# A change to a kernel

A Trainium2 kernel in raw Bass. Each change is traced through the code before it is run; then its result is given, and at the end why.

## The inputs

From the reference program:

~~~python
D_MODEL = 1024
BATCH = 1
SEQ = 1024
DEPTH = 2
D_MIX = D_MODEL
HEAD_DIM = 64
D_M = D_MIX // 4
M_HEADS = D_M // HEAD_DIM
M_CHUNK = 64
D_A = D_MIX // 4
A_HEADS = D_A // HEAD_DIM
IDX_HEADS = 4
IDX_DIM = 64
TOPK_MAX = 256
Q_BLOCK = 128
D_S = D_MIX // 2
S_HEADS = D_S // HEAD_DIM
S_GROUPS = 2
S_STATE = 128
S_CONV = 4
S_CHUNK = 64
CONV_DIM = D_S + 2 * S_GROUPS * S_STATE
ROPE_THETA = 500000.0
ROPE_DIM = HEAD_DIM // 4
D_FF = -(-8 * D_MODEL // (3 * 256)) * 256
EPS = 1e-6
N_IN = (4 * D_M + 2 * M_HEADS) + (3 * D_A + IDX_HEADS * IDX_DIM + IDX_DIM + IDX_HEADS) + (D_S + CONV_DIM + S_HEADS)
kernel_name = "hymba_style_mlstm_dsa_ssd_hybrid"
_drawn_inputs = setup_inputs
def setup_inputs(seed: int = 0) -> dict:
    key = jax.random.key(seed)
    ks = jax.random.split(key, 18)
    f32 = jnp.float32
    nrm = lambda k, shape, s: jax.random.normal(k, shape, f32) * s
    x = jax.random.normal(ks[0], (BATCH, SEQ, D_MODEL), f32)
    positions = jnp.broadcast_to(jnp.arange(SEQ, dtype=jnp.int32), (BATCH, SEQ))
    norm_w = 1.0 + nrm(ks[1], (DEPTH, 4, D_MODEL), 0.02)
    w_in = nrm(ks[2], (DEPTH, D_MODEL, N_IN), D_MODEL ** -0.5)
    i_bias = nrm(ks[3], (DEPTH, M_HEADS), 0.1)
    f_bias = jax.random.uniform(ks[4], (DEPTH, M_HEADS), f32, 3.0, 6.0)
    mlstm_gate_bias = jnp.concatenate([i_bias, f_bias], axis=-1)
    mlstm_norm_w = 1.0 + nrm(ks[5], (DEPTH, D_M), 0.02)
    conv_w = nrm(ks[6], (DEPTH, S_CONV, CONV_DIM), S_CONV ** -0.5)
    conv_b = nrm(ks[7], (DEPTH, CONV_DIM), 0.02)
    dt0 = jnp.exp(jax.random.uniform(ks[8], (DEPTH, S_HEADS), f32, math.log(1e-3), math.log(1e-1)))
    dt_bias = dt0 + jnp.log(-jnp.expm1(-dt0))
    a_log = jnp.log(jax.random.uniform(ks[9], (DEPTH, S_HEADS), f32, 1.0, 16.0))
    d_skip = 1.0 + nrm(ks[10], (DEPTH, S_HEADS), 0.1)
    ssd_norm_w = 1.0 + nrm(ks[11], (DEPTH, D_S), 0.02)
    w_out = nrm(ks[12], (DEPTH, D_MIX, D_MODEL), D_MIX ** -0.5)
    w_gate = nrm(ks[13], (DEPTH, D_MODEL, D_FF), D_MODEL ** -0.5)
    w_up = nrm(ks[14], (DEPTH, D_MODEL, D_FF), D_MODEL ** -0.5)
    w_down = nrm(ks[15], (DEPTH, D_FF, D_MODEL), D_FF ** -0.5)
    return {"x": x, "positions": positions, "norm_w": norm_w, "w_in": w_in,
            "mlstm_gate_bias": mlstm_gate_bias, "mlstm_norm_w": mlstm_norm_w,
            "conv_w": conv_w, "conv_b": conv_b, "dt_bias": dt_bias, "a_log": a_log,
            "d_skip": d_skip, "ssd_norm_w": ssd_norm_w, "w_out": w_out,
            "w_gate": w_gate, "w_up": w_up, "w_down": w_down}
def setup_inputs(seed=0):
    import zlib
    import numpy as np
    out = dict(_drawn_inputs(seed))
    spreads = {}
    factors = {}
    for name, (base, spread) in spreads.items():
        noise = np.random.default_rng([zlib.crc32(name.encode()), seed]).standard_normal(out[name].shape)
        drawn = base * np.exp(spread * noise) if base else spread * noise
        out[name] = __import__('jax').numpy.asarray(drawn.astype(out[name].dtype))
    for name, factor in factors.items():
        out[name] = (out[name] * factor).astype(out[name].dtype)
    return out
~~~

## The kernel

This version passes the check below. Parts that the changes do not touch are left out, as marked.

~~~python
from contextlib import ExitStack
import numpy as np
import concourse.bass as bass
from concourse import mybir
F32 = mybir.dt.float32
F32R = mybir.dt.float32r
F16 = mybir.dt.float16
BF16 = mybir.dt.bfloat16
U8 = mybir.dt.uint8
I32 = mybir.dt.int32
ACT = mybir.ActivationFunctionType
ALU = mybir.AluOpType
AX = mybir.AxisListType
P = 128
D = 1024
S = 1024
DEPTH = 2
KT = D // P
NT = S // P
PLACES = 4
ROWS = 2
HALF = 512
# ... lines 23 to 27 left out
DFF = 2816
FB = DFF // 256
# ... lines 30 to 44 left out
U_XBC, U_SZ, U_MO, U_MQ, U_MK, U_MV = 10, 18, 22, 24, 26, 28
# ... lines 46 to 54 left out
N_FORMS = 14 + 18 * (FB - 1) + 4
# ... lines 56 to 61 left out
        self.sem, self.per_layer = sem, per_layer
# ... lines 63 to 87 left out
def build(nc, x, positions, norm_w, w_in, gate_b, m_norm_w, conv_w, conv_b, dt_bias, a_log, d_skip, s_norm_w,
# ... lines 89 to 93 left out
    with ctx:
        def sb(name, shape, dt=F32, stack=ctx):
            return stack.enter_context(nc.sbuf_tensor(name, shape, dt))
        signals = {}
        def sig(name, per_layer):
            if name not in signals:
                signals[name] = Signal(ctx.enter_context(nc.semaphore(name)), per_layer)
            return signals[name]
        ps = ctx.enter_context(nc.psum_tensor("ps", [P, 8, HALF], F32))
# ... lines 103 to 109 left out
        KB = 1024
        act_hi = [at(32 * KB * h, f"act_hi{h}", [P, KT, HALF], F32R) for h in range(2)]
        act_lo = [at(32 * KB * h + 16 * KB, f"act_lo{h}", [P, KT, HALF], F32R) for h in range(2)]
        RAW, SPLIT, CONST = 64 * KB, 72 * KB, 88 * KB
# ... lines 114 to 127 left out
        def after(name, shape, dt=F32):
# ... lines 129 to 202 left out
        ring_hi = [at(a, f"ring_hi{i}", [P, HALF], F32R) for i, (a, b) in enumerate(ring_at)]
        ring_lo = [at(b, f"ring_lo{i}", [P, HALF], F32R) for i, (a, b) in enumerate(ring_at)]
        ring_sum = [at(b, f"ring_sum{i}", [P, HALF]) for i, (a, b) in enumerate(ring_at)]
        ff_raw = [at(DOWN0, "ff_raw0", [P, 2 * D]), at(RAW, "ff_raw1", [P, 2 * D])]
        gate_t = at(SPLIT, "gate_t", [P, 2, S])
        up_t = at(SPLIT + 8 * KB, "up_t", [P, 2, S])
# ... lines 209 to 270 left out
        f_in = [sig("f_in0", 16 * (FB + FB // 2 + 1)), sig("f_in1", 16 * (FB + FB // 2))]
        f_sum = sig("f_sum", 5 * 2 * FB)
        f_hi = sig("f_hi", N_FORMS)
        f_lo = sig("f_lo", N_FORMS)
        f_done = sig("f_done", N_FORMS)
        def pair(raw_t):
            return raw_t[:, :].rearrange("p (k n) -> p k n", n=2 * P)
        def weight_part(raw_t, k_half, unit):
            return pair(raw_t)[:, 4 * k_half:4 * k_half + 4, unit * P:(unit + 1) * P]
        WEIGHT_SUM = {1: ((0, 1), (1, 1), ALU.subtract), 2: ((0, 0), (1, 1), ALU.add), 3: ((1, 0), (0, 0), ALU.subtract),
                      4: ((1, 0), (1, 1), ALU.add), 6: ((0, 0), (0, 1), ALU.add)}
        WEIGHT_PART = {0: (1, 1), 5: (0, 0)}
# ... lines 283 to 285 left out
        SUMMED = {1: 1, 2: 2, 3: 3, 4: 4, 6: 5}
        PRODUCT_BANK = (0, 1, 2, 3, 0, 1, 2)
        DRAINED = {1: 2, 2: 4, 3: 6, 4: 7, 5: 9, 6: 10}
        FIRST = -7
        PIECES = ((0, 1), (0, 0), (1, 0), (1, 1))
# ... lines 291 to 330 left out
        def first_hi(act, L, u):
            if u == 0:
                act.wait_ge(*sm_in(L, 64))
                src = smw[:, :, :].rearrange("p k n -> p (k n)")
            else:
                act.wait_ge(*raw_in[u % 2](L, raw_wait(u)))
                src = raw[u % 2][:, :]
            act.activation(whi[u % 2][:, :], src, ACT.Copy).then_inc(w_hi.sem, 1)
        def first_lo(pool, L, u):
            pool.wait_ge(*w_hi(L, u + 1))
            src = smw[:, :, :].rearrange("p k n -> p (k n)") if u == 0 else raw[u % 2][:, :]
# ... lines 342 to 367 left out
        def layer(L):
# ... lines 369 to 515 left out
            def a_scalar(act):
# ... lines 517 to 565 left out
                def conv_taps(u):
# ... lines 567 to 572 left out
                    for k in range(4):
                        act.activation(tap[k][:, :], stage[u % 2][:, k:k + S], ACT.Identity,
                                       bias=convc[:, u - U_XBC, 4:5] if k == 3 else 0.0,
                                       scale=convc[:, u - U_XBC, k:k + 1]).then_inc(taps.sem, 1)
# ... lines 577 to 639 left out
                def gate_rows():
# ... lines 641 to 643 left out
                    act.activation(arow[0:SH, :], bank[0:SH, :], ACT.Copy).then_inc(aux_free[s].sem, 1)
# ... lines 645 to 669 left out
                if L == 0:
                    act.wait_ge(rot_step.sem, 8)
                    act.activation(sinf[:, :], ang, ACT.Sin).then_inc(rot_act.sem, 1)
                    act.activation(half_sin, ang, ACT.Sin, scale=0.5).then_inc(rot_act.sem, 1)
# ... lines 674 to 737 left out
            def a_tensor(pe):
                def quarter(u, q):
# ... lines 740 to 822 left out
                else:
                    pe.wait_ge(*y_add(L - 1, 2 + NT * FB - 1))
# ... lines 825 to 944 left out
            def a_vector(v):
                def angles():
# ... lines 947 to 953 left out
                    v.tensor_scalar(turns, turns, 12582912.0, None, ALU.subtract).then_inc(rot_step.sem, 1)
# ... lines 955 to 1017 left out
                def gate_maxima():
# ... lines 1019 to 1024 left out
                    v.drain()
                    then(v.tensor_tensor(dec_row, mpl[:, 0:NT], mpl[:, NT:2 * NT], ALU.subtract))
                def gate_decays():
# ... lines 1028 to 1034 left out
                    v.drain()
# ... lines 1036 to 1052 left out
                for m in range(NT * AH):
# ... lines 1054 to 1056 left out
                    src = tap[m % 2][:, 0:width[c]]
                    if h == 0:
                        v.tensor_scalar(sc, src, iwc[:, c, 0:1], None, ALU.mult).then_inc(acc.sem, 1)
# ... lines 1060 to 1099 left out
                def lo_rows(c):
                    v.wait_ge(*c_hi(L, c + 1))
                    v.tensor_tensor(lo_tile(c, 2, 4), ps[:, 6 + c % 2, 256:512].rearrange("p (k n) -> p k n", n=P),
                                    hi_tile(c, 2, 4).bitcast(F32), ALU.subtract).then_inc(c_lo.sem, 1)
# ... lines 1104 to 1118 left out
                def count(op):
                    for c in blocks:
                        v.tensor_scalar(tie(c), of(c), at(kth, c), 0.0, op, ALU.add, accum_out=at(held, c))
                    v.drain()
                FIRST = 32 - EARLY + 1
                v.memset(kth[:, :], 0.0)
                v.drain()
# ... lines 1126 to 1128 left out
                v.drain()
                v.tensor_scalar(bits, short, 1 << 30, None, ALU.bitwise_xor)
                v.drain()
                for b in range(30, -1, -1):
# ... lines 1133 to 1137 left out
                    v.drain()
# ... lines 1139 to 1143 left out
                    v.drain()
# ... lines 1145 to 1148 left out
                v.drain()
                def choose(c, part):
                    sc, eq, nth = of(c), tie(c), order[:, 0:width[c]]
                    v.drain()
# ... lines 1153 to 1158 left out
                    if part == 3:
                        v.scalar_tensor_tensor(out=sc, in0=sc, scalar=at(kth, c), in1=eq, op0=ALU.is_gt, op1=ALU.add)
                        v.drain()
                        v.tensor_scalar(sc, sc, 1.0, -NEG, ALU.subtract, ALU.mult).then_inc(selected.sem, 1)
# ... lines 1163 to 1223 left out
            x_out = [sig(f"x_out{s}", 16 * NT // 2) for s in range(2)]
# ... lines 1225 to 1231 left out
            d_hi = sig("d_hi", NT)
# ... lines 1233 to 1247 left out
                return form_sum[i] if i in TOKEN_SUM else normed_q[TOKEN_PART[i][0]][TOKEN_PART[i][1]]
            def token_hi(act, i, cols):
                act.activation(form_hi[i][:, :, cols], token_form(i)[:, :, cols], ACT.Copy).then_inc(t_hi.sem, 1)
            def token_lo(engine, i, cols, done):
# ... lines 1252 to 1278 stand in the diff
                    pe.wait_ge(*d_hi(L, t - 1))
                for j in range(KT):
                    mm = pe.transpose(tiles(turn_bank(t))[:, j], mixn[t % 2][:, j * P:(j + 1) * P], ident[:, :])
                mm.then_inc(d_turn.sem, 1)
            def stats(act, done, at_count, src, junk, s):
                act.activation(junk, src, ACT.Square, accum_out=small[:, s:s + 1]).then_inc(done.sem, 1)
                act.wait_ge(*done(L, at_count + 1))
                act.activation(small[:, s + 1:s + 2], small[:, s:s + 1], ACT.Ln, bias=EPS, scale=1.0 / D).then_inc(done.sem, 1)
                act.wait_ge(*done(L, at_count + 2))
                act.activation(small[:, s + 2:s + 3], small[:, s + 1:s + 2], ACT.Exp, scale=-0.5).then_inc(done.sem, 1)
# ... lines 1289 to 1295 left out
            def b_sync(sp):
# ... lines 1297 to 1304 left out
                def x_tile(t):
                    if t >= 2:
                        sp.wait_ge(*x_out[t % 2](L, 16 * (t // 2)))
# ... lines 1308 to 1324 left out
                sp.dma_start(nrow[0][:, :], row(L, norm_w)[:, 1].broadcast_to([P, D])).then_inc(d_par.sem, 16)
                sp.dma_start(nrow[1][:, :], row(L, norm_w)[:, 2].broadcast_to([P, D])).then_inc(d_par.sem, 16)
# ... lines 1327 to 1331 left out
                sp.dma_start(pair(ff_raw[0]), row(L, wg_v)[0, :, :, 0:2 * P]).then_inc(f_in[0].sem, 16)
                sp.wait_ge(*wo_lo_v(L, KT - WO_POOL))
                sp.dma_start(pair(ff_raw[1]), row(L, wu_v)[0, :, :, 0:2 * P]).then_inc(f_in[1].sem, 16)
                for t in range(NT):
                    sp.wait_ge(*d_x(L, t + 1))
                    sp.dma_start(xmid[t * P:(t + 1) * P, :], xres[t % 2][:, :]).then_inc(x_out[t % 2].sem, 16)
                    if t + 2 < NT:
                        x_tile(t + 2)
                for s in range(2):
                    sp.wait_ge(*x_out[s](L, 16 * NT // 2))
                    sp.sem_inc(sp_end.sem, 1)
            def b_gpsimd(pool):
# ... lines 1344 to 1347 left out
                def w_out_lo(i):
                    k = WO_ORDER[i]
                    pool.wait_ge(*wo_hi(L, i + 1))
                    pool.tensor_tensor(wolo[k][:, :], wo_raw(k), wohi[k][:, :].bitcast(F32), ALU.subtract).then_inc(wo_lo_p.sem, 1)
# ... lines 1352 to 1534 left out
            def b_scalar(act):
                act.preload_act_table_set("natural_log_exp_and_others")
                def rows(c, b):
                    s = c % ROWS
                    dst, src = ((rw[s][:, 0:4], tiles(bank(0))), (rw[s][:, 4:8], tiles(bank(1))), (rw[s][:, 8:12], tiles(bank(0))),
# ... lines 1540 to 1543 left out
                    act.activation(dst, src, ACT.Copy).then_inc(rowed.sem, 1)
# ... lines 1545 to 1560 left out
                def finish_m(c):
# ... lines 1562 to 1565 left out
                    act.activation(small[:, M_RS:M_RS + MH], small[:, M_RS:M_RS + MH], ACT.Exp, scale=-0.5).then_inc(m_stat.sem, 1)
                def finish_s(c):
# ... lines 1568 to 1579 left out
                    act.activation(small[:, S_RS:S_RS + SG], small[:, S_RS:S_RS + SG], ACT.Exp, scale=-0.5).then_inc(s_stat.sem, 1)
# ... lines 1581 to 1585 left out
                def to_hi_m(c):
                    act.wait_ge(*gated(L, c + 1))
                    act.activation(hi_tile(c, 0, 2), catf[:, :, :], ACT.Copy).then_inc(hi_m.sem, 1)
                def to_hi_s(c, b=2):
                    act.wait_ge(*cat_s(L, c + 1))
                    act.activation(hi_tile(c, 4, 8), tiles(bank(b)), ACT.Copy).then_inc(hi_s.sem, 1)
                def w_out_scale(n):
                    k = SCALED[n]
                    act.wait_ge(*wo_in[k](L, 16))
                    act.activation(wo_raw(k), wo_raw(k), ACT.Identity, bias=0.0, scale=wnorm[:, k:k + 1]).then_inc(wo_scaled.sem, 1)
                def w_out_hi(i):
# ... lines 1597 to 1603 left out
                    act.activation(wohi[k][:, :], wo_raw(k), ACT.Copy).then_inc(wo_hi.sem, 1)
# ... lines 1605 to 1639 left out
                def untransposed(t):
# ... lines 1641 to 1644 left out
                    ins.then_inc(d_hi.sem, 1)
                for t in range(NT):
# ... lines 1647 to 1659 left out
                    if t == 5:
                        act.wait_ge(*d_hi(L, 4))
                        token_hi(act, 1, EVERY)
                        first_form_hi(act, 0)
# ... lines 1664 to 1671 stand in the diff
                untransposed(NT - 1)
                act.wait_ge(*t_sum(L, 4))
# ... lines 1674 to 1683 stand in the diff
            def b_vector(v):
                col = lambda k, n, w: small[:, k:k + n].rearrange("p (h e) -> p h e", e=1).broadcast_to([P, n, w])
                def m_then(c, n, ins):
                    ins.then_inc(m_v.sem, 1)
# ... lines 1688 to 1769 left out
                for i in range(WO_POOL, KT):
                    k = WO_ORDER[i]
                    v.wait_ge(*wo_hi(L, i + 1))
                    v.tensor_tensor(wolo[k][:, :], wo_raw(k), wohi[k][:, :].bitcast(F32), ALU.subtract).then_inc(wo_lo_v.sem, 1)
                v.wait_ge(*d_par(L, 32))
                for t in range(NT):
                    s = t % 2
                    if t == NT - 1:
                        v.wait_ge(*d_mm(L, NT))
                        v.wait_ge(*d_hi(L, NT - 1))
# ... lines 1780 to 1788 left out
                    v.wait_ge(*d_s2(L, 3 * t + 3))
                    v.scalar_tensor_tensor(out=mixn[s][:, :], in0=xres[s][:, :], scalar=small[:, 8 * s + 6:8 * s + 7],
                                           in1=nrow[1][:, :], op0=ALU.mult, op1=ALU.mult).then_inc(d_xn.sem, 1)
                    if t == 5:
# ... lines 1793 to 1806 stand in the diff
                token_sum(v, 4, LAST)
                lo(2, LAST, 6)
# ... lines 1809 to 1843 stand in the diff
                    sp.dma_start(engine_dst, src).then_inc(f_in[s].sem, 16)
                def load_gate(k, f_needed, s):
                    load(pair(ff_raw[s]), f_needed, row(L, wg_v)[0, :, :, cols_of(k)], s)
                def load_up(k, f_needed, s):
                    load(pair(ff_raw[s]), f_needed, row(L, wu_v)[0, :, :, cols_of(k)], s)
                def load_down(k, f_needed, s):
                    load(ff_raw[s][:, :].rearrange("p (j n) -> p j n", n=D), f_needed,
                         row(L, w_down)[0, cols_of(k), :].rearrange("(j p) n -> p j n", p=P), s)
# ... lines 1852 to 1863 stand in the diff
                    if t == 0:
                        sp.wait_ge(*f_done(L, end + 3))
                    if t == 4:
                        sp.wait_ge(*f_done(L, end + 5))
                        sp.dma_start(nrow_e[0][:, :], row(L, norm_w)[:, 3].broadcast_to([P, D])).then_inc(e_par.sem, 16)
                        if N < DEPTH:
                            sp.dma_start(nrow_e[1][:, :], row(N, norm_w)[:, 0].broadcast_to([P, D])).then_inc(n1_in.sem, 16)
                    sp.dma_start(resid[t], xmid[t * P:(t + 1) * P, :]).then_inc(e_in[t % 2].sem, 16)
# ... lines 1872 to 1878 left out
                for s in range(2):
                    sp.wait_ge(*e_out[s](L, 16 * NT // 2))
                    sp.sem_inc(e_end.sem, 1)
            def e_gpsimd(pool):
                def form_lo_part(i, f, slot, place):
                    pool.wait_ge(*f_hi(L, f + 1))
                    src = flat_form(ring_sum[slot]) if i in WEIGHT_SUM else weight_part(ff_raw[place[0]], *WEIGHT_PART[i])
                    pool.tensor_tensor(flat_form(ring_lo[slot]), src, flat_form(ring_hi[slot]).bitcast(F32), ALU.subtract)\
                        .then_inc(f_lo.sem, 1)
                def down_lo(q, f, slot, place):
                    pool.wait_ge(*f_hi(L, f + 1))
                    pool.tensor_tensor(ring_lo[slot][:, :], down_part(ff_raw[place[0]], q), ring_hi[slot][:, :].bitcast(F32), ALU.subtract)\
                        .then_inc(f_lo.sem, 1)
                def hid_lo(k, n):
                    pool.wait_ge(*h_hi(L, 4 * k + n + 1))
# ... lines 1894 to 1900 stand in the diff
                    form_lo_part(2, f0 + 9, 3, gate_place(i, p))
                    form_lo_part(3, f0 + 10, 4, gate_place(i, p))
                    hid_lo(k, 1)
                    form_lo_part(4, f0 + 11, 5, gate_place(i, p))
                    hid_lo(k, 2)
                    form_lo_part(5, f0 + 12, 0, gate_place(i, p))
                    form_lo_part(6, f0 + 13, 1, gate_place(i, p))
                    hid_lo(k, 3)
                    for q in range(4):
                        down_lo(q, f0 + 14 + q, 2 + q, down_place(i, p))
                    for j in range(6):
                        form_lo_part(j, f0 + 18 + j, j, next_place(i, p))
                pool.wait_ge(*t_hi(L, 4))
                token_lo(pool, 3, EARLIER, t_lo_p)
                if N < DEPTH:
# ... lines 1916 to 1930 stand in the diff
                    for p in range(2):
                        turn_of(2 * i + p, i, p)
                k, f0 = FB - 1, cycle(FB - 1)
                form_lo_part(6, f0 + 6, 0, (1, 0))
# ... lines 1935 to 1943 left out
                for t in range(NT):
                    pool.wait_ge(*e_yn(L, t + 1))
                    pool.wait_ge(*e_in[t % 2](L, 16 * (NT // 2)))
                    pool.tensor_tensor(resid[t], resid[t], yacc[t][:, :], ALU.add).then_inc(e_x.sem, 1)
                    if N < DEPTH and t in (2, 3):
                        first_lo(pool, N, t - 2)
# ... lines 1950 to 1956 stand in the diff
                        act.wait_ge(*f_done(L, f - 5))
                        src = weight_part(ff_raw[place[0]], *WEIGHT_PART[i])
                    act.activation(flat_form(ring_hi[slot]), src, ACT.Copy).then_inc(f_hi.sem, 1)
                def down_hi(q, f, slot, place):
# ... lines 1961 to 1972 stand in the diff
                    if n == 0 and not (isinstance(k, int) and k == 0):
# ... lines 1974 to 1986 stand in the diff
                    form_hi_part(2, f0 + 9, 3, r, gate_place(i, p))
                    form_hi_part(3, f0 + 10, 4, r, gate_place(i, p))
                    hid_hi(k, 1)
                    form_hi_part(4, f0 + 11, 5, r, gate_place(i, p))
# ... lines 1991 to 1997 stand in the diff
                    down_hi(1, f0 + 15, 3, down_place(i, p))
                    gate(k + 1, 0)
                    down_hi(2, f0 + 16, 4, down_place(i, p))
                    down_hi(3, f0 + 17, 5, down_place(i, p))
                    form_hi_part(0, f0 + 18, 0, r + 1, next_place(i, p))
                    gate(k + 1, 1)
                    form_hi_part(1, f0 + 19, 1, r + 1, next_place(i, p))
                    gate(k + 1, 2)
# ... lines 2006 to 2025 stand in the diff
                    for p in range(2):
                        turn_of(2 * i + p, i, p)
                k, f0 = FB - 1, cycle(FB - 1)
                up_products(k, f0)
                form_hi_part(6, f0 + 6, 0, up_item(k), (1, 0))
# ... lines 2031 to 2037 left out
                def stat_y(t):
                    act.wait_ge(*y_add(L, 2 + NT * (FB - 1) + t + 1))
                    if t >= 4:
                        act.wait_ge(*e_yn(L, t - 3))
                    stats(act, e_stat, 3 * t, yacc[t][:, :], square[:, :], STAT_Y + 3 * (t % 4))
                def stat_x(t):
                    act.wait_ge(*e_x(L, t + 1))
                    if t >= 4:
                        act.wait_ge(*a_xn(N, t - 3))
                    norm_stat(act, N, t, resid[t], square[:, :], STAT_X + 3 * (t % 4))
                for step in range(NT + 3):
# ... lines 2049 to 2052 left out
                    if N < DEPTH and 2 <= step < NT + 2:
                        stat_x(step - 2)
                    if N < DEPTH and step >= 3:
                        norm_hi(act, N, step - 3)
                    if step < NT:
                        stat_y(step)
# ... lines 2059 to 2081 stand in the diff
                        s, n, bank = aux(("norm", t))
                        if n >= 1:
                            pe.wait_ge(*aux_free[s](N, n))
                        else:
                            pe.wait_ge(*m_drain(L, 10 * 2 * FB))
                        pe.wait_ge(*a_xn(N, t + 1))
# ... lines 2088 to 2091 left out
                    for t in range(NT):
                        if t % (NT // 2) == 0:
                            pe.wait_ge(*h_lo(L, 4 * k + 2 + 4 * t // NT))
# ... lines 2095 to 2102 left out
                                                   start=(j == 0 and m == 0), stop=(j == 1 and m == 2))
                        mm.then_inc(y_ps.sem, 1)
                        if turning and t >= 3:
                            turn_next(t - 3)
# ... lines 2107 to 2113 stand in the diff
                    down(k, f0 + 14, (2, 3, 4, 5), turn_bank)
                pe.wait_ge(*t_lo_p(L, 2))
# ... lines 2116 to 2128 stand in the diff
                    for p in range(2):
                        turn_of(2 * i + p)
                k, f0 = FB - 1, cycle(FB - 1)
                for i in range(7):
                    product(i, f0 + i, i % 6, up_item(k))
                pe.wait_ge(*m_drain(L, 10 * (2 * FB - 1) + DRAINED[5]))
                down(k, f0 + 7, (1, 2, 3, 4), last_bank, N < DEPTH)
            def e_vector(v):
                def form_sum_part(i, f, slot, place):
                    v.wait_ge(*f_in[place[0]](L, 16 * place[1]))
                    v.wait_ge(*f_done(L, f - 5))
# ... lines 2140 to 2172 stand in the diff
                    v.tensor_tensor(piece(up_t, n), piece(up_t, n), piece(gate_t, n), ALU.mult).then_inc(hidden.sem, 1)
                def add_tile(k, t, place):
                    v.wait_ge(*y_ps(L, NT * k + t + 1))
                    if t == 0:
# ... lines 2177 to 2189 stand in the diff
                    drain_up(k, f0, 4)
                    form_sum_part(3, f0 + 10, 4, gate_place(i, p))
                    hid(k, 1)
                    drain_up(k, f0, 5)
                    form_sum_part(4, f0 + 11, 5, gate_place(i, p))
                    hid(k, 2)
                    drain_up(k, f0, 6)
                    hid(k, 3)
# ... lines 2198 to 2220 stand in the diff
                    for p in range(2):
                        turn_of(2 * i + p, i, p)
                k, f0 = FB - 1, cycle(FB - 1)
                form_sum_part(6, f0 + 6, 0, (1, FB + FB // 2))
                drain_up(k, f0, 1)
                hid(k, 0)
                for j in range(2, 5):
                    drain_up(k, f0, j)
                hid(k, 1)
                drain_up(k, f0, 5)
                hid(k, 2)
                drain_up(k, f0, 6)
                hid(k, 3)
                v.wait_ge(*e_par(L, 16))
                if N < DEPTH:
                    v.wait_ge(*n1_in(N, 16))
                for step in range(NT + 3):
# ... lines 2238 to 2240 left out
                    if 0 <= t < NT:
                        s = STAT_Y + 3 * (t % 4)
                        v.wait_ge(*e_stat(L, 3 * t + 3))
                        v.scalar_tensor_tensor(out=yacc[t][:, :], in0=yacc[t][:, :], scalar=small[:, s + 2:s + 3],
                                               in1=nrow_e[0][:, :], op0=ALU.mult, op1=ALU.mult).then_inc(e_yn.sem, 1)
# ... lines 2246 to 2275 left out
        for L in range(DEPTH):
# ... lines 2277 to 2295 left out
~~~

## The check

Each version is built for the chip and then run in the instruction-level simulator with its race detector on. The run must end, and the outputs must be finite and agree with the reference within bounds. A version can fail by a data race, a semaphore race, a deadlock, NaN or inf, wrong values, a read of memory that it has not written, or a refusal by the build. The simulator fills memory that was never written with NaN and refuses most reads of bytes that still belong to an earlier tile. The race detector takes semaphore waits and drains, with what follows from them, as order. Queue order serves between TensorE's matmuls and transposes, except in the row-tile case below; on another engine it does not order a compute instruction's write after an earlier compute instruction's read, whatever the distance. It also counts as data races, when nothing orders them, two engines on one PSUM bank and 32-partition quadrant, reads included; two matmuls from different row tiles of one tiling mode into one bank and quadrant; and two Pool instructions in which different Q7 cores both read or both write the same 16 partitions, the cores being counted from each operand's start partition. A wait on an engine's compute instruction covers its earlier compute instructions. Most reads of SBUF or PSUM bytes last written under another tensor's name are refused, padding included.

## Change 1, to the kernel above

~~~diff
--- before.py
+++ after.py
@@ -1252,27 +1252,95 @@
                 engine.tensor_tensor(form_lo[i][:, :, cols], token_form(i)[:, :, cols], form_hi[i][:, :, cols].bitcast(F32),
                                      ALU.subtract).then_inc(done.sem, 1)
             flat_form = lambda a: tiles(a[:, :])
-            def first_sum(v, i):
-                if i == 1:
-                    v.wait_ge(*f_in[0](L, 16))
+            OPENING = ((0, 0), (0, 1), (1, 0), (1, 1), (0, 2), (0, 3), (0, 4), (0, 5), (0, 6), (1, 2), (1, 3), (1, 4), (1, 5), (1, 6))
+            FIRST_SUM = {(0, 1): 1, (1, 1): 2, (0, 2): 3, (0, 3): 4, (0, 4): 5, (0, 6): 6}
+            FIRST_DRAIN = {(0, 1): 2, (1, 1): 4, (0, 2): 6, (0, 3): 8, (0, 4): 9, (0, 5): 11, (0, 6): 12}
+            FIRST_STEP = {2: 2, 3: 5, 5: 7, 6: 8, 4: 6, 9: 11}
+            opening = lambda r: isinstance(r, int) and r == 0
+            early = lambda r, i: isinstance(r, int) and r == 1 and i < 2
+            summed = lambda r, i: FIRST_SUM[r, i] if opening(r) or early(r, i) else 5 * r + SUMMED[i]
+            drained = lambda r, i: FIRST_DRAIN[r, i] if opening(r) or early(r, i) else 10 * r + DRAINED[i]
+            product_bank = lambda r, i: 4 + i if early(r, i) else PRODUCT_BANK[i]
+            def first_sum(v, f):
+                s, i = OPENING[f]
+                v.wait_ge(*f_in[s](L, 16))
                 a, b, op = WEIGHT_SUM[i]
-                v.tensor_tensor(flat_form(ring_sum[(i + 5) % 6]), weight_part(ff_raw[0], *a), weight_part(ff_raw[0], *b), op)\
+                v.tensor_tensor(flat_form(ring_sum[(f + 5) % 6]), weight_part(ff_raw[s], *a), weight_part(ff_raw[s], *b), op)\
                  .then_inc(f_sum.sem, 1)
-            def first_form_hi(act, i):
+            def first_form_hi(act, f):
+                s, i = OPENING[f]
                 if i in WEIGHT_SUM:
-                    act.wait_ge(*f_sum(L, SUMMED[i]))
-                    src = flat_form(ring_sum[(i + 5) % 6])
+                    act.wait_ge(*f_sum(L, summed(s, i)))
+                    src = flat_form(ring_sum[(f + 5) % 6])
                 else:
-                    act.wait_ge(*f_in[0](L, 16))
-                    src = weight_part(ff_raw[0], *WEIGHT_PART[i])
-                act.activation(flat_form(ring_hi[(i + 5) % 6]), src, ACT.Copy).then_inc(f_hi.sem, 1)
-            def first_form_lo(pool, i):
-                pool.wait_ge(*f_hi(L, i + 1))
-                src = flat_form(ring_sum[(i + 5) % 6]) if i in WEIGHT_SUM else weight_part(ff_raw[0], *WEIGHT_PART[i])
-                pool.tensor_tensor(flat_form(ring_lo[(i + 5) % 6]), src, flat_form(ring_hi[(i + 5) % 6]).bitcast(F32),
+                    act.wait_ge(*f_in[s](L, 16))
+                    src = weight_part(ff_raw[s], *WEIGHT_PART[i])
+                act.activation(flat_form(ring_hi[(f + 5) % 6]), src, ACT.Copy).then_inc(f_hi.sem, 1)
+            def first_form_lo(pool, f):
+                s, i = OPENING[f]
+                pool.wait_ge(*f_hi(L, f + 1))
+                src = flat_form(ring_sum[(f + 5) % 6]) if i in WEIGHT_SUM else weight_part(ff_raw[s], *WEIGHT_PART[i])
+                pool.tensor_tensor(flat_form(ring_lo[(f + 5) % 6]), src, flat_form(ring_hi[(f + 5) % 6]).bitcast(F32),
                                    ALU.subtract).then_inc(f_lo.sem, 1)
             def turn_bank(t):
                 return ps[:, 4 + 2 * (t % 2):6 + 2 * (t % 2), :].rearrange("p a b -> p (a b)")
+            e_par = sig("e_par", 16)
+            m_first = sig("m_first", 2 * FB)
+            m_drain = sig("m_drain", 10 * 2 * FB)
+            silu = sig("silu", 4 * FB)
+            hidden = sig("hidden", 4 * FB)
+            h_hi = sig("h_hi", 4 * FB)
+            h_lo = sig("h_lo", 4 * FB)
+            y_ps = sig("y_ps", NT * FB)
+            e_stat = sig("e_stat", 3 * NT)
+            e_yn = sig("e_yn", NT)
+            e_in = [sig(f"e_in{s}", 16 * NT // 2) for s in range(2)]
+            e_end = sig("e_end", 2)
+            last_bank = lambda t: ps[:, 0:2, :].rearrange("p a b -> p (a b)") if t % 2 == 0 else turn_bank(1)
+            STAT_X, STAT_Y = 64, 76
+            N = L + 1
+            cycle = lambda k: 7 + 18 * k
+            up_item = lambda k: 2 * k + 1
+            gate_item = lambda k: 2 * k + 2
+            up_place = lambda i, p: (1, 3 * i + 1) if p == 0 else (0, 3 * i + 3)
+            gate_place = lambda i, p: (0, 3 * i + 2) if p == 0 else (1, 3 * i + 3)
+            down_place = lambda i, p: (1, 3 * i + 2) if p == 0 else (0, 3 * i + 4)
+            next_place = lambda i, p: (0, 3 * i + 3) if p == 0 else (1, 3 * i + 4)
+            cols_of = lambda k: bass.ds(2 * P * k, 2 * P)
+            piece = lambda t, n: t[:, PIECES[n][1], PIECES[n][0] * HALF:(PIECES[n][0] + 1) * HALF]
+            quarter_of = lambda t, i, j: t[:, j, i * HALF:(i + 1) * HALF]
+            down_part = lambda raw_t, q: raw_t[:, :].rearrange("p (j n) -> p j n", n=D)[:, q // 2, (q % 2) * HALF:(q % 2 + 1) * HALF]
+            def drain(v, t, i, f, r):
+                src = ps[:, product_bank(r, i), :]
+                def add(quarter, op, after):
+                    q = quarter_of(t, *quarter)
+                    if after:
+                        v.wait_ge(*m_drain(L, FIRST_STEP[after] if opening(r) else 10 * r + after))
+                    v.tensor_tensor(q, q, src, op).then_inc(m_drain.sem, 1)
+                def copy(quarter):
+                    v.tensor_copy(quarter_of(t, *quarter), src).then_inc(m_drain.sem, 1)
+                v.wait_ge(*f_done(L, f + 1))
+                if i == 1:
+                    v.wait_ge(*m_first(L, r + 1))
+                    add((0, 1), ALU.add, 0)
+                    copy((1, 1))
+                if i == 2:
+                    add((0, 0), ALU.add, 0)
+                    add((1, 1), ALU.add, 2)
+                if i == 3:
+                    add((0, 0), ALU.add, 3)
+                    copy((1, 0))
+                if i == 4:
+                    add((0, 0), ALU.add, 5)
+                if i == 5:
+                    add((1, 0), ALU.add, 6)
+                    add((1, 1), ALU.subtract, 4)
+                if i == 6:
+                    add((1, 1), ALU.add, 9)
+            def first_product(act, t, f, r):
+                act.wait_ge(*f_done(L, f + 1))
+                act.activation(quarter_of(t, 0, 1), ps[:, product_bank(r, 0), :], ACT.Copy)
+                act.activation(quarter_of(t, 0, 0), ps[:, product_bank(r, 0), :], ACT.Copy, scale=-1.0).then_inc(m_first.sem, 1)
             def turn_normed(pe, t):
                 pe.wait_ge(*d_xn(L, t + 1))
                 if t >= 2:
@@ -1664,8 +1732,8 @@
                     if t == 6:
                         act.wait_ge(*t_sum(L, 1))
                         token_hi(act, 0, EVERY)
-                        for i in range(1, 4):
-                            first_form_hi(act, i)
+                        for f in range(1, 4):
+                            first_form_hi(act, f)
                 token_hi(act, 3, EARLIER)
                 act.wait_ge(*t_sum(L, 3))
                 token_hi(act, 4, EARLIER)
@@ -1674,10 +1742,12 @@
                 token_hi(act, 2, LAST)
                 act.wait_ge(*d_hi(L, NT))
                 token_hi(act, 3, LAST)
+                first_form_hi(act, 4)
                 act.wait_ge(*t_sum(L, 5))
                 token_hi(act, 4, LAST)
-                first_form_hi(act, 4)
                 first_form_hi(act, 5)
+                act.wait_ge(*x_out[0](L, 16 * NT // 2))
+                first_product(act, gate_t, 0, 0)
                 for i in (5, 6):
                     act.wait_ge(*t_sum(L, i + 1))
                     token_hi(act, i, EVERY)
@@ -1793,14 +1863,15 @@
                         v.wait_ge(*d_hi(L, 4))
                         token_sum(v, 0, EVERY)
                     if t == 6:
-                        for i in range(1, 4):
-                            first_sum(v, i)
+                        first_sum(v, 1)
+                        first_sum(v, 3)
                 def lo(i, cols, at_hi):
                     v.wait_ge(*t_hi(L, at_hi))
                     token_lo(v, i, cols, t_lo_v)
                 lo(2, EARLIER, 3)
                 v.wait_ge(*d_xn(L, NT))
                 first_sum(v, 4)
+                first_sum(v, 5)
                 lo(4, EARLIER, 5)
                 v.wait_ge(*d_hi(L, NT))
                 token_sum(v, 2, LAST)
@@ -1809,35 +1880,10 @@
                 lo(3, LAST, 7)
                 lo(4, LAST, 8)
                 token_sum(v, 5, EVERY)
+                drain(v, gate_t, 1, 1, 0)
                 token_sum(v, 6, EVERY)
                 lo(5, EVERY, 9)
                 lo(6, EVERY, 10)
-            e_par = sig("e_par", 16)
-            m_first = sig("m_first", 2 * FB)
-            m_drain = sig("m_drain", 10 * 2 * FB)
-            silu = sig("silu", 4 * FB)
-            hidden = sig("hidden", 4 * FB)
-            h_hi = sig("h_hi", 4 * FB)
-            h_lo = sig("h_lo", 4 * FB)
-            y_ps = sig("y_ps", NT * FB)
-            e_stat = sig("e_stat", 3 * NT)
-            e_yn = sig("e_yn", NT)
-            e_in = [sig(f"e_in{s}", 16 * NT // 2) for s in range(2)]
-            e_end = sig("e_end", 2)
-            last_bank = lambda t: ps[:, 0:2, :].rearrange("p a b -> p (a b)") if t % 2 == 0 else turn_bank(1)
-            STAT_X, STAT_Y = 64, 76
-            N = L + 1
-            cycle = lambda k: 7 + 18 * k
-            up_item = lambda k: 2 * k + 1
-            gate_item = lambda k: 2 * k + 2
-            up_place = lambda i, p: (1, 3 * i + 1) if p == 0 else (0, 3 * i + 3)
-            gate_place = lambda i, p: (0, 3 * i + 2) if p == 0 else (1, 3 * i + 3)
-            down_place = lambda i, p: (1, 3 * i + 2) if p == 0 else (0, 3 * i + 4)
-            next_place = lambda i, p: (0, 3 * i + 3) if p == 0 else (1, 3 * i + 4)
-            cols_of = lambda k: bass.ds(2 * P * k, 2 * P)
-            piece = lambda t, n: t[:, PIECES[n][1], PIECES[n][0] * HALF:(PIECES[n][0] + 1) * HALF]
-            quarter_of = lambda t, i, j: t[:, j, i * HALF:(i + 1) * HALF]
-            down_part = lambda raw_t, q: raw_t[:, :].rearrange("p (j n) -> p j n", n=D)[:, q // 2, (q % 2) * HALF:(q % 2 + 1) * HALF]
             def e_sync(sp):
                 def load(engine_dst, f_needed, src, s):
                     sp.wait_ge(*f_lo(L, f_needed))
@@ -1852,12 +1898,15 @@
                 if N < DEPTH:
                     sp.wait_ge(*d_xn(L, NT))
                     parameters(sp, N)
-                with sp.Fori(0, FB // 2) as i:
+                def loads(k, p):
+                    load_gate(k + 1, 9 if isinstance(k, int) and k == 0 else cycle(k), p)
+                    load_down(k, cycle(k) + 7, 1 - p)
+                    load_up(k + 1, cycle(k) + 14, p)
+                for p in range(2):
+                    loads(p, p)
+                with sp.Fori(1, FB // 2) as i:
                     for p in range(2):
-                        k = 2 * i + p
-                        load_gate(k + 1, cycle(k), p)
-                        load_down(k, cycle(k) + 7, 1 - p)
-                        load_up(k + 1, cycle(k) + 14, p)
+                        loads(2 * i + p, p)
                 load_down(FB - 1, cycle(FB - 1), 0)
                 end = cycle(FB - 1)
                 for t in range(NT):
@@ -1894,7 +1943,8 @@
                     pool.tensor_tensor(piece(hlo, n), piece(up_t, n), piece(hhi, n).bitcast(F32), ALU.subtract).then_inc(h_lo.sem, 1)
                 def turn_of(k, i, p):
                     f0 = cycle(k)
-                    form_lo_part(6, f0 + 6, 0, up_place(i, p))
+                    if not (isinstance(k, int) and k == 0):
+                        form_lo_part(6, f0 + 6, 0, up_place(i, p))
                     form_lo_part(0, f0 + 7, 1, gate_place(i, p))
                     hid_lo(k, 0)
                     form_lo_part(1, f0 + 8, 2, gate_place(i, p))
@@ -1916,15 +1966,16 @@
                     clear_columns(pool)
                 first_form_lo(pool, 4)
                 first_form_lo(pool, 5)
-                form_lo_part(6, 6, 5, (0, 1))
+                for f in range(6, 9):
+                    form_lo_part(OPENING[f][1], f, (f + 5) % 6, (0, 1))
                 pool.wait_ge(*t_lo_v(L, 7))
                 pool.wait_ge(*t_lo_p(L, 3))
                 for t in range(NT):
                     ins = pool.memset(yacc[t][:, :], 0.0)
                     if t % 4 == 3:
                         ins.then_inc(y_add.sem, 1)
-                for j in range(6):
-                    form_lo_part(j, 7 + j, j, (1, 1))
+                for f in range(9, 14):
+                    form_lo_part(OPENING[f][1], f, (f + 5) % 6, (1, 1))
                 for p in range(2):
                     turn_of(p, 0, p)
                 with pool.Fori(1, FB // 2) as i:
@@ -1950,7 +2001,7 @@
             def e_scalar(act):
                 def form_hi_part(i, f, slot, r, place):
                     if i in WEIGHT_SUM:
-                        act.wait_ge(*f_sum(L, 5 * r + SUMMED[i]))
+                        act.wait_ge(*f_sum(L, summed(r, i)))
                         src = flat_form(ring_sum[slot])
                     else:
                         act.wait_ge(*f_in[place[0]](L, 16 * place[1]))
@@ -1961,12 +2012,8 @@
                     act.wait_ge(*f_in[place[0]](L, 16 * place[1]))
                     act.wait_ge(*f_done(L, f - 5))
                     act.activation(ring_hi[slot][:, :], down_part(ff_raw[place[0]], q), ACT.Copy).then_inc(f_hi.sem, 1)
-                def first_product(t, f):
-                    act.wait_ge(*f_done(L, f + 1))
-                    act.activation(quarter_of(t, 0, 1), ps[:, PRODUCT_BANK[0], :], ACT.Copy)
-                    act.activation(quarter_of(t, 0, 0), ps[:, PRODUCT_BANK[0], :], ACT.Copy, scale=-1.0).then_inc(m_first.sem, 1)
                 def gate(k, n):
-                    act.wait_ge(*m_drain(L, 20 * k + (1, 7, 8, 10)[n]))
+                    act.wait_ge(*m_drain(L, (1, 9, 10, 12)[n] if isinstance(k, int) and k == 0 else 20 * k + (1, 7, 8, 10)[n]))
                     act.activation(piece(gate_t, n), piece(gate_t, n), ACT.Silu).then_inc(silu.sem, 1)
                 def hid_hi(k, n):
                     act.wait_ge(*hidden(L, 4 * k + n + 1))
@@ -1974,13 +2021,13 @@
                         act.wait_ge(*y_ps(L, NT * k))
                     act.activation(piece(hhi, n), piece(up_t, n), ACT.Copy).then_inc(h_hi.sem, 1)
                 def up_products(k, f0):
-                    if not (isinstance(k, int) and k == 0):
-                        act.wait_ge(*h_lo(L, 4 * k))
-                    first_product(up_t, f0)
+                    act.wait_ge(*h_lo(L, 4 * k))
+                    first_product(act, up_t, f0, up_item(k))
                 def turn_of(k, i, p):
                     f0, r = cycle(k), gate_item(k)
-                    up_products(k, f0)
-                    form_hi_part(6, f0 + 6, 0, up_item(k), up_place(i, p))
+                    if not (isinstance(k, int) and k == 0):
+                        up_products(k, f0)
+                        form_hi_part(6, f0 + 6, 0, up_item(k), up_place(i, p))
                     form_hi_part(0, f0 + 7, 1, r, gate_place(i, p))
                     hid_hi(k, 0)
                     form_hi_part(1, f0 + 8, 2, r, gate_place(i, p))
@@ -1991,7 +2038,7 @@
                     hid_hi(k, 2)
                     form_hi_part(5, f0 + 12, 0, r, gate_place(i, p))
                     act.wait_ge(*hidden(L, 4 * k + 2))
-                    first_product(gate_t, f0 + 7)
+                    first_product(act, gate_t, f0 + 7, r)
                     form_hi_part(6, f0 + 13, 1, r, gate_place(i, p))
                     hid_hi(k, 3)
                     down_hi(0, f0 + 14, 2, down_place(i, p))
@@ -2006,20 +2053,20 @@
                     gate(k + 1, 3)
                     for j in range(2, 6):
                         form_hi_part(j, f0 + 18 + j, j, r + 1, next_place(i, p))
-                act.wait_ge(*x_out[0](L, 16 * NT // 2))
-                first_product(gate_t, 0)
-                form_hi_part(6, 6, 5, 0, (0, 1))
-                form_hi_part(0, 7, 0, 1, (1, 1))
-                form_hi_part(1, 8, 1, 1, (1, 1))
+                form_hi_part(4, 6, 5, 0, (0, 1))
+                form_hi_part(5, 7, 0, 0, (0, 1))
+                act.wait_ge(*x_out[1](L, 16 * NT // 2))
+                first_product(act, up_t, 2, 1)
+                form_hi_part(6, 8, 1, 0, (0, 1))
                 gate(0, 0)
                 form_hi_part(2, 9, 2, 1, (1, 1))
                 form_hi_part(3, 10, 3, 1, (1, 1))
                 form_hi_part(4, 11, 4, 1, (1, 1))
+                form_hi_part(5, 12, 5, 1, (1, 1))
                 gate(0, 1)
-                form_hi_part(5, 12, 5, 1, (1, 1))
+                form_hi_part(6, 13, 0, 1, (1, 1))
                 gate(0, 2)
                 gate(0, 3)
-                act.wait_ge(*x_out[1](L, 16 * NT // 2))
                 for p in range(2):
                     turn_of(p, 0, p)
                 with act.Fori(1, FB // 2) as i:
@@ -2059,23 +2106,23 @@
             def e_tensor(pe):
                 def product(i, f, slot, r):
                     pe.wait_ge(*f_lo(L, f + 1))
-                    later = not (isinstance(r, int) and r == 0)
+                    later = not opening(r) and not early(r, i)
                     if i == 0 and later:
                         pe.wait_ge(*m_drain(L, 10 * (r - 1) + DRAINED[4]))
                     if i == 1 and later:
                         pe.wait_ge(*m_drain(L, 10 * (r - 1) + DRAINED[5]))
                     if i == 2 and later:
-                        pe.wait_ge(*m_drain(L, 10 * (r - 1) + DRAINED[6]))
+                        pe.wait_ge(*m_drain(L, drained(r - 1, 6)))
                     if i == 4:
                         pe.wait_ge(*m_first(L, r + 1))
                     if i == 5:
-                        pe.wait_ge(*m_drain(L, 10 * r + DRAINED[1]))
+                        pe.wait_ge(*m_drain(L, drained(r, 1)))
                     if i == 6:
-                        pe.wait_ge(*m_drain(L, 10 * r + DRAINED[2]))
+                        pe.wait_ge(*m_drain(L, drained(r, 2)))
                     wh, wl = flat_form(ring_hi[slot]), flat_form(ring_lo[slot])
                     for k in range(4):
                         for m, (w, a) in enumerate(((wh, form_hi[i]), (wh, form_lo[i]), (wl, form_hi[i]))):
-                            mm = pe.matmul(ps[:, PRODUCT_BANK[i], :], w[:, k], a[:, k], start=(k == 0 and m == 0), stop=(k == 3 and m == 2))
+                            mm = pe.matmul(ps[:, product_bank(r, i), :], w[:, k], a[:, k], start=(k == 0 and m == 0), stop=(k == 3 and m == 2))
                     mm.then_inc(f_done.sem, 1)
                 def down(k, f, slots, place, turning=False):
                     def turn_next(t):
@@ -2107,7 +2154,7 @@
                     pe.sem_inc(f_done.sem, 4)
                 def turn_of(k):
                     f0 = cycle(k)
-                    for i in range(7):
+                    for i in range(2 if isinstance(k, int) and k == 0 else 0, 7):
                         product(i, f0 + i, i % 6, up_item(k))
                     for i in range(7):
                         product(i, f0 + 7 + i, (i + 1) % 6, gate_item(k))
@@ -2116,13 +2163,16 @@
                 pe.wait_ge(*d_mix(L, NT - 1))
                 product(0, 0, 5, 0)
                 product(1, 1, 0, 0)
+                pe.wait_ge(*d_hi(L, NT - 1))
+                product(0, 2, 1, 1)
                 turn_normed(pe, NT - 1)
+                product(1, 3, 2, 1)
                 pe.wait_ge(*d_mix(L, NT))
                 for i in range(2, 7):
                     pe.wait_ge(*t_lo_v(L, i + 1))
                     if i == 3:
                         pe.wait_ge(*t_lo_p(L, 3))
-                    product(i, i, (i + 5) % 6, 0)
+                    product(i, i + 2, (i + 7) % 6, 0)
                 for k in range(2):
                     turn_of(k)
                 with pe.Fori(1, FB // 2) as i:
@@ -2140,33 +2190,6 @@
                     a, b, op = WEIGHT_SUM[i]
                     v.tensor_tensor(flat_form(ring_sum[slot]), weight_part(ff_raw[place[0]], *a), weight_part(ff_raw[place[0]], *b), op)\
                      .then_inc(f_sum.sem, 1)
-                def drain(t, i, f, r):
-                    def add(quarter, op, after):
-                        q = quarter_of(t, *quarter)
-                        v.wait_ge(*m_drain(L, 10 * r + after))
-                        v.tensor_tensor(q, q, ps[:, PRODUCT_BANK[i], :], op).then_inc(m_drain.sem, 1)
-                    def copy(quarter):
-                        v.tensor_copy(quarter_of(t, *quarter), ps[:, PRODUCT_BANK[i], :]).then_inc(m_drain.sem, 1)
-                    v.wait_ge(*f_done(L, f + 1))
-                    if i == 1:
-                        v.wait_ge(*m_first(L, r + 1))
-                        q = quarter_of(t, 0, 1)
-                        v.tensor_tensor(q, q, ps[:, PRODUCT_BANK[i], :], ALU.add).then_inc(m_drain.sem, 1)
-                        copy((1, 1))
-                    if i == 2:
-                        q = quarter_of(t, 0, 0)
-                        v.tensor_tensor(q, q, ps[:, PRODUCT_BANK[i], :], ALU.add).then_inc(m_drain.sem, 1)
-                        add((1, 1), ALU.add, 2)
-                    if i == 3:
-                        add((0, 0), ALU.add, 3)
-                        copy((1, 0))
-                    if i == 4:
-                        add((0, 0), ALU.add, 5)
-                    if i == 5:
-                        add((1, 0), ALU.add, 6)
-                        add((1, 1), ALU.subtract, 4)
-                    if i == 6:
-                        add((1, 1), ALU.add, 9)
                 def hid(k, n):
                     v.wait_ge(*silu(L, 4 * k + n + 1))
                     v.wait_ge(*m_drain(L, 10 * up_item(k) + (1, 7, 8, 10)[n]))
@@ -2177,13 +2200,17 @@
                         v.wait_ge(*y_add(L, NT * k + 2))
                     v.tensor_tensor(yacc[t][:, :], yacc[t][:, :], place(t), ALU.add).then_inc(y_add.sem, 1)
                 def drain_up(k, f0, i):
-                    drain(up_t, i, f0 + i, up_item(k))
+                    drain(v, up_t, i, f0 + i, up_item(k))
                 def turn_of(k, i, p):
                     f0, r = cycle(k), gate_item(k)
-                    form_sum_part(6, f0 + 6, 0, up_place(i, p))
-                    drain_up(k, f0, 1)
-                    hid(k, 0)
-                    drain_up(k, f0, 2)
+                    if isinstance(k, int) and k == 0:
+                        drain_up(k, f0, 2)
+                        hid(k, 0)
+                    else:
+                        form_sum_part(6, f0 + 6, 0, up_place(i, p))
+                        drain_up(k, f0, 1)
+                        hid(k, 0)
+                        drain_up(k, f0, 2)
                     form_sum_part(1, f0 + 8, 2, gate_place(i, p))
                     drain_up(k, f0, 3)
                     form_sum_part(2, f0 + 9, 3, gate_place(i, p))
@@ -2198,23 +2225,24 @@
                     form_sum_part(6, f0 + 13, 1, gate_place(i, p))
                     v.wait_ge(*hidden(L, 4 * k + 4))
                     for j in range(1, 7):
-                        drain(gate_t, j, f0 + 7 + j, r)
+                        drain(v, gate_t, j, f0 + 7 + j, r)
                     form_sum_part(1, f0 + 19, 1, next_place(i, p))
                     for t in range(NT):
                         add_tile(k, t, turn_bank)
                     for j in range(2, 5):
                         form_sum_part(j, f0 + 18 + j, j, next_place(i, p))
-                form_sum_part(6, 6, 5, (0, 1))
-                drain(gate_t, 1, 1, 0)
-                drain(gate_t, 2, 2, 0)
-                form_sum_part(1, 8, 1, (1, 1))
-                drain(gate_t, 3, 3, 0)
+                form_sum_part(4, 6, 5, (0, 1))
+                drain(v, up_t, 1, 3, 1)
+                form_sum_part(6, 8, 1, (0, 1))
+                drain(v, gate_t, 2, 4, 0)
                 form_sum_part(2, 9, 2, (1, 1))
-                drain(gate_t, 4, 4, 0)
+                drain(v, gate_t, 3, 5, 0)
                 form_sum_part(3, 10, 3, (1, 1))
-                drain(gate_t, 5, 5, 0)
+                drain(v, gate_t, 4, 6, 0)
                 form_sum_part(4, 11, 4, (1, 1))
-                drain(gate_t, 6, 6, 0)
+                drain(v, gate_t, 5, 7, 0)
+                drain(v, gate_t, 6, 8, 0)
+                form_sum_part(6, 13, 0, (1, 1))
                 for p in range(2):
                     turn_of(p, 0, p)
                 with v.Fori(1, FB // 2) as i:
~~~

### Trace

1. Hunks in order.
 - Helpers: `OPENING` gives the first 14 products a (stream, form) order. `FIRST_SUM`, `FIRST_DRAIN`, `FIRST_STEP`, `summed`, `drained` and `product_bank` replace plain formulas; `drain` and `first_product` move up with their signals.
 - b_scalar: forms f=1..3 are renamed, `first_form_hi(act, 4)` moves before the `t_sum` 5 wait, and the gate `first_product` moves before `token_hi` 5 and 6.
 - b_vector: sums f=1, 3, 4, 5; `drain(v, gate_t, 1, 1, 0)` goes before `token_sum(v, 6, ...)`.
 - e_sync: k=0,1 are peeled; the first gate reload needs f_lo 9.
 - e_gpsimd, e_scalar, e_tensor, e_vector: opening reordered; up products 0 and 1 go to banks 4 and 5.

2. Slots. `(f + 5) % 6` gives f0..f13 = 5,0,1,2,3,4,5,0,1,2,3,4,5,0. The tensor queue uses (0,f0,slot5), (0→1: f1,slot0), up 0 at f2 slot 1, up 1 at f3 slot 2. Then `product(i, i + 2, (i + 7) % 6, 0)` gives f4 slot 3, f5 slot 4, f6 slot 5, f7 slot 0, f8 slot 1. `turn_of(0)` with i=2..6 gives f9..f13 in slots 2,3,4,5,0. All agree with the writers, and f14 takes slot 1 as before.

3. f_sum. Vector order is f1, f3, f4, f5, f6, f8, f9, f10, f11, f13, so counts 1..10. `FIRST_SUM` holds (0,1):1, (1,1):2, (0,2):3, (0,3):4, (0,4):5, (0,6):6. Stream 1 forms 2,3,4,6 use 5+2, 5+3, 5+4, 5+5 = 7,8,9,10. Form 1 of item 2 is 11. These are exact.

4. Ring reuse. f6 waits f_done 1 (slot 5 held f0); f7 waits 2; f8 waits 3; f9 waits 4; f13 waits 8. Each names the product that last read that slot. For a summed form, the scalar engine's f_sum wait carries the Vector's f_done wait with it.

5. m_drain. Vector order: gate 1 →1,2; up 1 →3,4; gate 2 →5,6; gate 3 →7,8; gate 4 →9; gate 5 →10,11; gate 6 →12. `FIRST_DRAIN` matches 2,4,6,8,9,11,12. Is every read-after-write waited for? Quarter (1,1): copy 2, add waits 2; subtract waits `FIRST_STEP[4]`=6; last add waits 11. Quarter (0,0): write 5, then waits 5 and 7. Quarter (1,0): copy 8, waits 8. Up 2 then makes 13,14 and waits 12, past its copy at 4. From there the formula 10*r+DRAINED holds: 14,16,17,19,20.

6. Activation of gate pieces: `(1, 9, 10, 12)` for quarters (0,1),(0,0),(1,0),(1,1). Their final writes are 1, 9, 10, 12. `hid(0, 0)` waits 11, while up (0,1) was final at 3; the wait is later than needed but already reached at 14.

7. PSUM. Can up product 0 overwrite bank 4 while the normed tile 6 is still read? `turn_bank(6)` is banks 4,5, and the tensor queue now has `pe.wait_ge(*d_hi(L, NT - 1))`, that is 7 tiles read. Tile 7 goes to banks 6,7, away from 4,5. Bank 0 is rewritten at f6 after m_first 1, bank 1 at f7 after m_drain 2, bank 2 at f8 after m_drain 6.

8. Up products 2..6 use banks 2,3,0,1,2. Product 2 waits `drained(0, 6)`=12, which covers gate drains of banks 3 (8), 0 (9), 1 (11) and 2 (12). So the weak-looking waits m_first 2 at i=4 and `drained(1, 1)`=4 at i=5 are backed by queue order on TensorE. Product 6 waits 14. Item 2 then waits 17, 19, 20 for banks 0, 1, 2. Banks 4,5 go to `down` only after the queue has waited m_first 2 and m_drain 12, beyond reads 3 and 4. Whole-bank clearing by a `start` matmul, which the Trainium skill describes under PSUM, hits no open group, since 4 and 5 are separate banks.

9. Weight buffers. Does reload at f_lo 9 overwrite a live form? Stream 0 ends at f8, so f_lo 9 covers all seven. Raw 1 is next replaced by the down load at 14, after f13. The gate-form load of raw 0 is replaced at 21. Counts f_in (16 and 32) remain in the same order, and f2, f3 wait `f_in[1]` 16. `Fori(1, FB // 2)` plus two peeled turns still makes ten.

10. Possible circular wait at the tensor queue: product f2 stands before `turn_normed(pe, NT - 1)`. It needs f_lo 3, whose f_hi 3 comes at scalar t=6, from `f_in[1]`; by the printed lines that load needs only `wo_lo_v`. f3 needs f_sum 2, made by Vector at t=6. d_hi 7 was already awaited by Vector before d_xn 8, so it does not depend on tile 7's turn. The calls of `first_form_lo` for 0..3 are left out; their signature still fits.

11. Vector drains gate 1 before token sum 6. It needs f_done 2 and m_first 1; scalar reaches m_first 1 after t_sum 5, already issued by Vector. Scalar next needs t_sum 6 and 7, which follow. Then form 4 sum, m_first 2 (f_done 3), drain up 1 (f_done 4), sum f8, f_hi 9, all advancing. f_sum 9 needs f_done 7, thus f_lo 7, issued by Pool from f_hi 7. f_sum 10 comes after gate 6, f_done 9, whose f_hi 9 stands earlier on the scalar queue. No cycle.

12. Earlier writes into shared bytes. `gate_t` was written after t_sum 7 and is now written after t_sum 5; the x_out 0 wait precedes it, and up_t follows the moved x_out 1 wait. Could a token source lie under `gate_t`? The x_out waits tie these tiles to xres, live through the whole loop in which normed quarters are filled, so normed data there is implausible; the exact addresses are left out. m_first orders Vector's quarter writes.

13. `first_sum(v, 5)` now writes ring_sum[4] after d_xn NT but before `v.wait_ge(*d_hi(L, NT))`. Formerly slot 4 was first touched after d_hi NT. Its address is in left-out lines (`ring_at`). Slot 3 is written at that same point, which suggests row parameters or similar freed at d_xn. No printed line shows a conflict.

14. Symbolic turns: `opening` and `early` demand an int, so loop trips use the formulas; `up_products` is skipped only at k=0. h_lo, m_first and f_done totals are unchanged.

15. Weighing: counters, slots and banks agree and no cycle appears. The riskiest printed access is banks 4,5, closed by the new d_hi 7 wait; the remaining doubt is the unseen address of ring slot 4 and of gate_t's neighbours. The forecast is a pass.

Verdict before the run: it passes the check (chance of passing: 80 in 100).

### Result

The version passed the check.

## Why change 1 passed

A near version failed with a data race:

~~~text
RaceCondition: Single-core race (core 0)
WRITE(ff_raw0) without proper synchronization with prior op READ(ff_raw0) which is Activation instruction #634, but this WRITE is only synchronized with Activation instructions through #633. The current op is SDMA packets on HWDGE queue of SP (qSPDynamicHW) engines 0,1,2,3,4,5,6,7,8,9,10,11,12,13,14,15 (#103 on engine 0).
Prior Instruction I-5719 : ACT Activation wait:S[f_done]>=2 out=[dt.float32r@ring_hi0_set:[[512, 128], [1, 512]]] in=[dt.float32@ff_raw0_set:[[2048, 128], [256, 4], [1, 128]], 0, 1, 0] func=ActivationFunctionType.Copy  update:S[f_hi]++1
[cut]
~~~

From that version to this one:

~~~diff
--- before.py
+++ after.py
@@ -1899,10 +1899,13 @@
                     sp.wait_ge(*d_xn(L, NT))
                     parameters(sp, N)
-                with sp.Fori(0, FB // 2) as i:
+                def loads(k, p):
+                    load_gate(k + 1, 9 if isinstance(k, int) and k == 0 else cycle(k), p)
+                    load_down(k, cycle(k) + 7, 1 - p)
+                    load_up(k + 1, cycle(k) + 14, p)
+                for p in range(2):
+                    loads(p, p)
+                with sp.Fori(1, FB // 2) as i:
                     for p in range(2):
-                        k = 2 * i + p
-                        load_gate(k + 1, cycle(k), p)
-                        load_down(k, cycle(k) + 7, 1 - p)
-                        load_up(k + 1, cycle(k) + 14, p)
+                        loads(2 * i + p, p)
                 load_down(FB - 1, cycle(FB - 1), 0)
                 end = cycle(FB - 1)
~~~

The easiest place to break was the first reload of `ff_raw[0]`. In the new `OPENING`, stream 0 supplies products f0, f1 and f4 to f8, so its last use is f8, not f6. The reload waits on `f_lo`, which Pool raises once per form.

The near version kept `load_gate(k + 1, cycle(k), p)`, and `cycle(0)` is 7. An `f_lo` of 7 covers only f0 to f6. The message names an Activation read of `ff_raw0` that waits `f_done` >= 2 and writes `ring_hi0`. That is `form_hi_part(5, 7, 0, 0, (0, 1))`, since 7 - 5 = 2. The DMA was ordered only through the instruction before it.

The passing line asks for `9 if isinstance(k, int) and k == 0`. Pool's ninth `f_lo` is f8's, and it waits `f_hi` 9. Behind that stand the Vector sum of f8 (`f_sum` 6), the Scalar copy of f7 earlier on the queue, and Pool's own f7 subtraction. By the stated checker rule, a wait on an engine's compute instruction covers its earlier compute instructions, so all stream 0 reads are ordered. The peeled `loads(p, p)` makes k an int, so the special case applies to k = 0, while k = 1 keeps `cycle(1)` = 25. The next reloads at 14 and 21 already cover f13 and later.

The trace in hindsight. The forecast was right. Step 9 decided it: "f_lo 9 covers all seven" is the protection whose absence the near run shows. Step 11 has one false item: "Scalar next needs t_sum 6 and 7, which follow". `token_sum(v, 5, EVERY)`, the sum awaited as `t_sum` 6, stands before the new drain; only the sum for 7 follows it. The conclusion of no cycle survives.

Step 10's "that load needs only wo_lo_v" rested on partly left-out queue lines. Step 12 called an overlap under `gate_t` "implausible", and step 13 left the address of ring slot 4 open; both rested on left-out lines. The result settles these for the simulator: no race or deadlock arose there. Behaviour on a chip was not run.

To carry over. When a change interleaves two streams in a shared form counter, recompute the count at which each raw buffer has its last reader, and check that every reload of it waits for that count instead of the old per-stream total.
